# A change to a kernel

A Trainium2 kernel in raw Bass. Each change is traced through the code before it is run; then its result is given, and at the end why.

## The inputs

From the reference program:

~~~python
D_MODEL = 1024
BATCH = 1
SEQ = 256
DEPTH = 2
DEC_BATCH = 1
DEC_SEQ = 64
PAST_LEN = 512
CHUNK = 64
N_A_LAYERS = DEPTH // 2
N_B_LAYERS = DEPTH - N_A_LAYERS
N_DENSE = (DEPTH + 1) // 2
N_MOE = DEPTH // 2
GDN_HEADS = 8
GDN_DK = 128
GDN_DV = 128
GDN_QK_W = GDN_HEADS * GDN_DK
GDN_V_W = GDN_HEADS * GDN_DV
GDN_CONV_DIM = 2 * GDN_QK_W + GDN_V_W
GDN_IN_W = GDN_CONV_DIM + GDN_V_W + 2 * GDN_HEADS
CONV_W = 4
FOX_HEADS = 16
FOX_HEAD_DIM = D_MODEL // FOX_HEADS
FOX_W = FOX_HEADS * FOX_HEAD_DIM
KV_PROJ_W = 2 * FOX_W + FOX_HEADS
Q_BLOCK = 128
D_FF = 2816
N_EXPERTS = 8
TOP_K = 2
D_FF_EXPERT = 2816
NORM_EPS = 1e-6
kernel_name = "yoco_gdn_fox_stream_step"
~~~

The reference program's inputs, by name, type and shape:

~~~text
x_prompt: float32 [1, 256, 1024]
x_sample: float32 [1, 64, 1024]
c_prompt: float32 [1, 1024]
c_sample: float32 [1, 1024]
cache_k: float32 [1, 512, 16, 64]
cache_v: float32 [1, 512, 16, 64]
cache_logf: float32 [1, 512, 16]
state_delta: float32 [1, 1, 8, 128, 128]
state_conv: float32 [1, 1, 3, 3072]
ada_w: float32 [2, 1024, 6144]
ada_b: float32 [2, 6144]
pre_mix_g: float32 [2, 1024]
post_mix_g: float32 [2, 1024]
pre_ffn_g: float32 [2, 1024]
post_ffn_g: float32 [2, 1024]
gdn_w_in: float32 [1, 1024, 4112]
gdn_conv_w: float32 [1, 4, 3072]
gdn_a_log: float32 [1, 8]
gdn_dt_bias: float32 [1, 8]
gdn_o_gain: float32 [1, 128]
gdn_w_out: float32 [1, 1024, 1024]
kv_norm_g: float32 [1024]
kv_ada_w: float32 [1024, 2048]
kv_ada_b: float32 [2048]
kv_w: float32 [1024, 2064]
kv_b_f: float32 [16]
fox_w_q: float32 [1, 1024, 1024]
fox_w_o: float32 [1, 1024, 1024]
ffn_w_gate: float32 [1, 1024, 2816]
ffn_w_up: float32 [1, 1024, 2816]
ffn_w_down: float32 [1, 2816, 1024]
moe_router_w: float32 [1, 1024, 8]
moe_router_b: float32 [1, 8]
moe_w_gate: float32 [1, 8, 1024, 2816]
moe_w_up: float32 [1, 8, 1024, 2816]
moe_w_down: float32 [1, 8, 2816, 1024]
~~~

## The kernel

This version passes the check below. Parts that the changes do not touch are left out, as marked.

~~~python
import numpy as np
import concourse.bass as bass
import concourse.mybir as mybir
from concourse.alu_op_type import AluOpType as ALU
from contextlib import ExitStack
F32 = mybir.dt.float32
F32R = mybir.dt.float32r
I32 = mybir.dt.int32
U32 = mybir.dt.uint32
ACT = mybir.ActivationFunctionType
AX = mybir.AxisListType
P = 128
D = 1024
KT = D // P
TP, TS = 256, 64
T = TP + TS
STREAMS = ((0, TP), (TP, TS))
TOKEN_TILES = ((0, 128), (128, 128), (256, 64))
PAST = 512
H, DK = 8, 128
GC = 2 * H + H // 2
QKV_T = 3 * H
# ... lines 23 to 26 left out
FT = FF // P
NE = 8
EPS = 1e-6
SLAB = 2048
RAW = 6
SPL = 3
# ... lines 33 to 36 left out
C_AT = 6
N_ADA = 6 * KT
ADA_GROUP = 8
ADA_ORDER = (0, 1, 2, 5, 6, 3, 4)
# ... lines 41 to 43 left out
        self.sem, self.n = sem, 0
    def take(self, count):
        before = self.n
        self.n += count
        return before
class Serial:
    def __init__(self, sem):
        self.sem, self.n = sem, 0
    def on(self, eng):
        def run(ins):
            ins.then_inc(self.sem, 1)
            self.n += 1
            eng.wait_ge(self.sem, self.n)
# ... lines 57 to 59 left out
def hbm_outputs(nc):
    out, order = {}, []
# ... lines 62 to 71 left out
UP_SLABS, DOWN_SLABS = 2 * sum(KT * n // SLAB for _, n in CHUNKS), FF // 256
# ... lines 73 to 76 left out
    for c, (c0, n) in enumerate(CHUNKS):
# ... lines 78 to 82 left out
UP = up_slabs()
def moe_parts(i, e, j):
    if j < UP_SLABS:
        _, name, k0, kts, c0, n = UP[j]
# ... lines 87 to 91 left out
    slabs, first = [], {}
    def cols(w, c0, n, kts=KT, k0=0):
# ... lines 94 to 117 left out
def ada_slabs(i):
    def wide(w, c0, c1):
        w = w.rearrange("(k p) n -> p k n", p=P)
# ... lines 121 to 131 stand in the diff
    return order
class Kernel:
    def __init__(self, nc, ctx, i, o):
        self.nc, self.ctx, self.i, self.o = nc, ctx, i, o
        self.slabs, self.first = slab_list(i)
# ... lines 137 to 141 left out
        self.place = {item: p for p, item in enumerate(self.ring)}
        sb = self.sb
        self.raw = sb("raw", [P, RAW, SLAB])
# ... lines 145 to 152 left out
        self.mod = sb("mod", [P, 2 * N_ADA + 2 * KT, 2])
        self.vec_b = sb("vec_b", [P, 89])
        self.coef = sb("coef", [P, KT, 2])
# ... lines 156 to 159 left out
        self.ps = [ctx.enter_context(nc.psum_tensor(f"bank{b}", [P, 512], F32)) for b in range(8)]
        self.raw_full = [self.sem(f"raw_full{s}") for s in range(RAW)]
        self.raw_split = self.sem("raw_split")
        self.hi_ready = self.sem("hi_ready")
        self.split_read = self.sem("split_read")
# ... lines 165 to 170 stand in the diff
        self.sig = {n: Signal(self.sem(f"mix_{n}")) for n in ("scaled", "added", "squared", "summed", "part", "logs", "root", "coef",
                                                              "times", "by_act", "by_dve", "hi", "lo", "crossed", "grown", "old", "turned", "copied")}
        self.rstd = self.x_flat[:, KT * T:KT * T + T]
        self.coef_next = sb("coef_next", [P, KT, 2])
        self.vec_a = self.x_flat[:, KT * T + T + 8:KT * T + T + 120]
        self.ada_sum = self.x_flat[:, KT * T + T + 120:KT * T + T + 128]
        self.mask = self.y_flat[:, KT * T:KT * T + 2 * P]
        self.stores = [self.sem("stores")]
# ... lines 179 to 182 left out
    def sb(self, name, shape, dt=F32):
        return self.ctx.enter_context(self.nc.sbuf_tensor(name, shape, dt))
    def sem(self, name):
        return self.ctx.enter_context(self.nc.semaphore(name))
    def split_buffers(self, stack, name):
        self.w_hi, self.w_lo = (stack.enter_context(self.nc.sbuf_tensor(f"{part}_{name}", [P, SPL, SLAB], F32R, side="right", align_bytes=128))
# ... lines 189 to 196 left out
    def slot(self, n):
        return self.at(n) % RAW
# ... lines 199 to 201 left out
    def load_next(self, sp):
# ... lines 203 to 210 left out
        else:
            for words, cols, kts, src in self.slabs[n]:
                width = sum(part[1] for part in self.slabs[n])
                sp.dma_start(self.slab_view(self.raw, p % RAW, words, cols, kts, width), src).then_inc(full, 16)
        self.loaded += 1
    def load_through(self, sp, p):
        while self.loaded <= min(p, len(self.ring) - 1):
            self.load_next(sp)
# ... lines 219 to 228 left out
    def split_hi(self, act, n):
        words = self.used(n)
        act.wait_ge(self.raw_full[self.slot(n)], self.full_count(n))
        if n >= SPL:
            act.wait_ge(self.split_read, n - SPL + 1)
        act.activation(self.halves_of(n)[0][:, 0:words], self.raw[:, self.slot(n), 0:words], ACT.Copy).then_inc(self.hi_ready, 1)
    def split_lo(self, dve, n):
        words = self.used(n)
        dve.wait_ge(self.raw_full[self.slot(n)], self.full_count(n))
        dve.wait_ge(self.hi_ready, n + 1)
        w_hi, w_lo = self.halves_of(n)
        dve.tensor_tensor(w_lo[:, 0:words], self.raw[:, self.slot(n), 0:words], w_hi[:, 0:words], ALU.subtract).then_inc(self.raw_split, 1)
    def ahead_hi(self, act, upto):
        while self.next_hi <= upto and self.next_hi < self.split_limit:
            self.split_hi(act, self.next_hi)
            self.next_hi += 1
    def ahead_lo(self, dve, upto):
        while self.next_lo <= upto and self.next_lo < self.split_limit:
            self.split_lo(dve, self.next_lo)
            self.next_lo += 1
    def ada_load(self, sp, n):
        if n >= 2 * SPL:
            sp.wait_ge(self.ada_read, n - 2 * SPL + 1)
        sp.dma_start(self.ada_ring[n % (2 * SPL)], self.ada_src[n]).then_inc(self.ada_full[n % (2 * SPL)], 16)
    def ada_tile(self, n):
        if ("ada", n) in self.place:
            return self.raw[:, self.place["ada", n] % RAW, :].rearrange("p (k n) -> p k n", n=512)
        return self.ada_ring[n % (2 * SPL)]
    def ada_arrived(self, pe, n):
        if ("ada", n) in self.place:
# ... lines 259 to 265 stand in the diff
        self.ada_first = groups[0]
        self.ada_total = len(groups) * (ADA_GROUP + 1)
        self.ada_done = {"pe": 0, "act": 0, "dve": 0}
    def ada_unit(self, eng, count):
        for _ in range(min(count, self.ada_total - self.ada_done[eng])):
# ... lines 271 to 273 left out
            yield g, j, g * ADA_GROUP + j
            if j == ADA_GROUP and count < ADA_GROUP:
                return
    def ada_pe(self, pe, count=1):
# ... lines 278 to 285 stand in the diff
                                     self.c_pad[:, half * (KT // 2) + q, C_AT - 2 * block:C_AT - 2 * block + 32],
                                     self.ada_tile(n)[:, q, :], start=(j == 0), stop=(j == ADA_GROUP - 1))
                last.then_inc(self.ada_read, 1)
            else:
                pe.wait_ge(self.ada_copied, g + 1)
                for q in range(4):
# ... lines 292 to 297 stand in the diff
                act.wait_ge(self.ada_read, n)
                act.activation(self.ada_rows[:], self.ada_banks(g)[0][:], ACT.Copy).then_inc(self.ada_copied, 1)
    def ada_dve(self, dve, count=1):
        for g, j, n in self.ada_unit("dve", count):
            if j == ADA_GROUP:
                dve.wait_ge(self.ada_turned, g + 1)
                tiles = slice(16 * ADA_ORDER[g], 16 * ADA_ORDER[g] + 16)
                mod = self.mod[:, tiles, :].rearrange("p (j q) s -> p q j s", q=4)
                bias = self.vec_a[:, tiles].rearrange("p (j q) -> p q j", q=4).unsqueeze(3).to_broadcast([P, 4, 4, 2])
                got = self.ada_banks(g)[1][:, 0:32].rearrange("p (q j s) -> p q j s", q=4, j=4)
                dve.tensor_tensor(mod, got, bias, ALU.add).then_inc(self.ada_kept, 1)
    def three(self, pe, out, w_hi, w_lo, x_hi, x_lo, start, stop):
        pe.matmul(out, w_hi, x_hi, start=start, stop=False)
        pe.matmul(out, w_hi, x_lo, start=False, stop=False)
        return pe.matmul(out, w_lo, x_hi, start=False, stop=stop)
# ... lines 313 to 315 left out
    def x_normed(self, kt, s):
        return self.ps[1 + kt // 2][:, kt % 2 * TP:kt % 2 * TP + TP] if s == 0 else self.ps[5][:, kt * TS:(kt + 1) * TS]
# ... lines 318 to 323 left out
SH_M, SC_M, GT_M, SH_F, SC_F, GT_F = range(6)
KV_MOD = N_ADA
def setup_phase(k):
    nc, i = k.nc, k.i
    x_tok = k.y_tok
    with nc.sbuf_tensor("row_squares", [P, D], F32) as row_squares, \
            nc.sbuf_tensor("rows_a", [112, P], F32) as rows_a, \
            nc.sbuf_tensor("rows_b", [89, P], F32) as rows_b, \
            nc.sbuf_tensor("conv_rows", [7, QKV_T * P], F32) as conv_rows, \
            nc.sbuf_tensor("block_masks", [P, 6, P], F32) as masks, \
            nc.sbuf_tensor("x_squares", [P, 3], F32) as ss, nc.sbuf_tensor("x_diag", [P, 3, P], F32) as diag, \
            nc.semaphore("rows_in") as rows_in, nc.semaphore("first_in") as first_in, nc.semaphore("x_root") as root, nc.semaphore("x_diag_ready") as diag_ready, \
            nc.semaphore("small_in") as small_in, nc.semaphore("const_ready") as const_ready, \
            nc.semaphore("turned") as turned, nc.semaphore("copied") as copied, \
            nc.semaphore("c_cleared") as cleared, nc.semaphore("c_ready") as cond_ready, nc.Block() as block:
        conds, first, loads, late = [], [], [], []
# ... lines 340 to 377 left out
        turns.append(([rows_a[:]], 112, k.vec_a[:].unsqueeze(1)))
        turns.append(([conv_rows[:, q * P:(q + 1) * P] for q in range(QKV_T)], 7, k.conv_cols[:]))
# ... lines 380 to 390 stand in the diff
            pool.memset(k.ones[:], 1.0)
            pool.memset(k.eps[:], EPS)
# ... lines 393 to 401 left out
            for n in range(6):
                size = 1 << n
                m = masks[:, n, :].rearrange("p (j r) -> p j r", r=2 * size)
                blocks, first, low = P // (2 * size), (size, 0)[n == 0], (1, -1)[n == 0]
# ... lines 406 to 414 left out
        def _(pe):
            def turn(n):
                ins, width, _ = turns[n]
                if n >= 2:
                    pe.wait_ge(copied, n - 1)
                for q, src in enumerate(ins):
                    last = pe.transpose(k.ps[6 + n % 2][:, q * width:(q + 1) * width], src, k.ident[0:src.shape[0], 0:src.shape[0]])
                last.then_inc(turned, 1)
            pe.wait_ge(const_ready, 1)
# ... lines 424 to 434 stand in the diff
                    out = k.x_normed(kt, t // 2)[:, t0 % TP:t0 % TP + nt]
                    pe.matmul(out, x_tok[0:nt, t, kt * P:(kt + 1) * P], diag[0:nt, t, 0:nt], start=True, stop=True)
# ... lines 437 to 444 stand in the diff
            for dst, src in conds:
                act.dma_start(dst, src).then_inc(rows_in, 16)
# ... lines 447 to 450 left out
            act.wait_ge(copied, 1)
# ... lines 452 to 459 left out
                if t < 2:
                    run(last)
# ... lines 462 to 471 stand in the diff
            dve.memset(k.c_pad[:], 0.0).then_inc(cleared, 1)
            dve.wait_ge(const_ready, 1)
            run = k.dve_chain.on(dve)
            for rs in (slice(0, TS), slice(TS, P)):
# ... lines 476 to 479 left out
            def copy(n):
                ins, width, dst = turns[n]
                dve.wait_ge(turned, n + 1)
                src = k.ps[6 + n % 2][:, 0:len(ins) * width].rearrange("p (q n) -> p q n", n=width)
# ... lines 484 to 490 stand in the diff
            last.then_inc(diag_ready, 1)
            for n in range(n_first, len(turns)):
                copy(n)
            dve.wait_ge(const_ready, 2)
# ... lines 495 to 503 stand in the diff
        self.residual, self.rstd = residual, k.rstd
        self.k_coef = k.coef_next if residual else k.coef
        take = {n: s.take for n, s in k.sig.items()}
        self.coef0, self.times0 = take["coef"](1), take["times"](KT // 2)
# ... lines 508 to 511 left out
        self.hi, self.lo = hi, lo
        return self
    def ready(self, pe, kt):
        pe.wait_ge(self.k.sig["lo"].sem, self.lo0 + kt + 1)
    def scaled(self, pe, kt):
        sig = self.k.sig
        if kt in BY_ACT:
            pe.wait_ge(sig["by_act"].sem, self.by_act0 + BY_ACT.index(kt) + 1)
        else:
            pe.wait_ge(sig["by_dve"].sem, self.by_dve0 + kt - len(BY_ACT) + 1)
    def scale_act(self, act, kt):
        k, sig = self.k, self.k.sig
        act.wait_ge(sig["times"].sem, self.times0 + kt // 2 + 1)
        for s, (c0, n) in enumerate(STREAMS):
            last = act.activation(k.yT[:, kt, c0:c0 + n], k.yT[:, kt, c0:c0 + n], ACT.Identity,
                                  scale=self.k_coef[:, kt, s:s + 1], bias=self.shift[:, kt, s:s + 1])
        last.then_inc(sig["by_act"].sem, 1)
    def scale_dve(self, dve, kt):
        k, sig = self.k, self.k.sig
        dve.wait_ge(sig["times"].sem, self.times0 + kt // 2 + 1)
        for s, (c0, n) in enumerate(STREAMS):
            last = dve.tensor_scalar(k.yT[:, kt, c0:c0 + n], k.yT[:, kt, c0:c0 + n], self.k_coef[:, kt, s:s + 1],
                                     self.shift[:, kt, s:s + 1], ALU.mult, ALU.add)
        last.then_inc(sig["by_dve"].sem, 1)
# ... lines 536 to 541 left out
        dve.tensor_tensor(self.k_coef[:], self.k_coef[:], self.gain.unsqueeze(2).to_broadcast([P, KT, 2]), ALU.mult).then_inc(k.sig["coef"].sem, 1)
    def early_act(self, act):
        act.wait_ge(self.k.sig["coef"].sem, self.coef0 + 1)
        for kt in BY_ACT:
# ... lines 546 to 550 left out
        dve.wait_ge(self.k.sig["coef"].sem, self.coef0 + 1)
        for kt in range(len(BY_ACT), KT):
            self.scale_dve(dve, kt)
    def act(self, act):
        k, sig = self.k, self.k.sig
        act.wait_ge(sig["coef"].sem, self.coef0 + 1)
# ... lines 557 to 560 left out
                act.wait_ge(sig["by_act"].sem, self.by_act0 + BY_ACT.index(kt) + 1)
            else:
                act.wait_ge(sig["by_dve"].sem, self.by_dve0 + kt - len(BY_ACT) + 1)
            act.activation(self.hi[:, kt, :], k.yT[:, kt, :], ACT.Copy).then_inc(sig["hi"].sem, 1)
        self.scale_act(act, 0)
        high(0)
        for kt in range(1, KT):
# ... lines 568 to 573 left out
        k, sig = self.k, self.k.sig
        run = k.dve_chain.on(dve)
        def low(kt):
            if self.hi is not None:
                dve.wait_ge(sig["hi"].sem, self.hi0 + kt + 1)
                dve.tensor_tensor(self.lo[:, kt, :], k.yT[:, kt, :], self.hi[:, kt, :], ALU.subtract).then_inc(sig["lo"].sem, 1)
# ... lines 580 to 590 left out
        dve.wait_ge(sig["coef"].sem, self.coef0 + 1)
        for kt in range(len(BY_ACT), KT):
            self.scale_dve(dve, kt)
        for kt in range(4, KT):
# ... lines 595 to 605 left out
        self.k, self.src, self.hi, self.lo = k, src, hi, lo
        self.hi0, self.lo0 = k.sig["hi"].take(KT), k.sig["lo"].take(KT)
    def ready(self, pe, kt):
        pe.wait_ge(self.k.sig["lo"].sem, self.lo0 + kt + 1)
    def act(self, act):
        for kt in range(KT):
            act.activation(self.hi[:, kt, :], self.src[:, kt, :], ACT.Copy).then_inc(self.k.sig["hi"].sem, 1)
    def dve(self, dve):
        for kt in range(KT):
            dve.wait_ge(self.k.sig["hi"].sem, self.hi0 + kt + 1)
            dve.tensor_tensor(self.lo[:, kt, :], self.src[:, kt, :], self.hi[:, kt, :], ALU.subtract).then_inc(self.k.sig["lo"].sem, 1)
def mixed_phase(k, n0, n_slabs, n_k, x_hi, x_lo, gate, gain, sums, renewal, row_out=None, modulation=False):
    nc, sig = k.nc, k.sig
# ... lines 619 to 621 left out
    take = {n: sig[n].take for n in sig}
# ... lines 623 to 629 left out
    with nc.Block() as block:
        cross_sum, grown_sum, old_sum, cross = (sums[:, n, 0:T] for n in range(4))
        grown = (sums[:, 4, 0:T], sums[:, 5, 0:T])
# ... lines 633 to 639 left out
                sp.wait_ge(sig["copied"].sem, copied0 + QKV_T // 4)
# ... lines 641 to 649 left out
        def _(pe):
            def bank_free(tile):
# ... lines 652 to 654 left out
                pe.wait_ge(sig["old"].sem, old0 + 2 * KT - 1)
# ... lines 656 to 664 left out
            dense_tiles(k, pe, n0, n_slabs, n_k, x_hi, x_lo, k.ps[0:6], bank_free, half_done=sig["part"].sem, last_slab=old_sums,
                        aside=begin_modulation if modulation else None)
# ... lines 667 to 670 left out
            pe.matmul(sum_bank, k.ones[:], k.squares[:, (KT - 1) % 2, :], start=False, stop=True).then_inc(sig["part"].sem, 1)
            modulate(2 if row_out is None else 1)
            pe.wait_ge(sig["crossed"].sem, crossed0 + KT)
            pe.matmul(cross_bank, k.ones[:], cross_sum, start=True, stop=True)
            pe.wait_ge(sig["grown"].sem, grown0 + KT - 1)
            pe.matmul(grown_bank, k.ones[:], grown_sum, start=True, stop=True).then_inc(sig["part"].sem, 1)
            modulate(3)
        @block.scalar
        def _(act):
            def stats(t):
                bank = k.ps[t % 6]
                if t == KT - 2:
                    act.wait_ge(sig["part"].sem, part0 + 1)
# ... lines 684 to 688 left out
                    act.wait_ge(sig["old"].sem, old0 + 2 * KT - 1)
# ... lines 690 to 694 left out
                    act.wait_ge(sig["grown"].sem, grown0 + t - 2)
# ... lines 696 to 702 left out
                act.activation(k.yT[:, kt, :] if kt else old_sum, k.xT[:, kt, :], ACT.Square).then_inc(sig["old"].sem, 1)
            act.wait_ge(sig["coef"].sem, coef0 + 1)
# ... lines 705 to 712 left out
            act.wait_ge(sig["part"].sem, part0 + 2)
            run(act.activation(r_y, sum_bank, ACT.Ln, scale=1.0 / D, bias=k.eps[:]))
            act.activation(r_y, r_y, ACT.Exp, scale=-0.5).then_inc(sig["root"].sem, 1)
            act.wait_ge(sig["crossed"].sem, crossed0 + KT + 1)
# ... lines 717 to 719 left out
        def _(dve):
            run = k.dve_chain.on(dve)
            def sum_up(t):
# ... lines 723 to 729 left out
                    dve.tensor_tensor(cross_sum, k.yT[:, t, :], k.xT[:, t, :], ALU.mult).then_inc(sig["crossed"].sem, 1)
                else:
                    dve.wait_ge(sig["crossed"].sem, crossed0 + t)
                    run(dve.tensor_tensor(cross, k.yT[:, t, :], k.xT[:, t, :], ALU.mult))
                    dve.tensor_tensor(cross_sum, cross_sum, cross, ALU.add).then_inc(sig["crossed"].sem, 1)
                if t:
                    dve.wait_ge(emptied, emptied0 + 2 * t + 2)
                    if t >= 2:
                        dve.wait_ge(sig["grown"].sem, grown0 + t - 1)
                    dve.tensor_tensor(grown_sum, grown_sum, grown[t % 2], ALU.add).then_inc(sig["grown"].sem, 1)
            renewal.coefs(dve)
            dve.tensor_tensor(k.coef[:], gate, gain.unsqueeze(2).to_broadcast([P, KT, 2]), ALU.mult).then_inc(sig["coef"].sem, 1)
            for s in range(n_slabs):
# ... lines 743 to 746 left out
                if s == 0 and row_out is not None:
                    for q in range(QKV_T // 4):
                        rows = slice(32 * (q % 4), 32 * (q % 4) + 6)
                        dve.tensor_copy(row_out[rows, q // 4, :], k.ps[6 + q // 4][rows, :]).then_inc(sig["copied"].sem, 1)
                if s == 0:
                    for kt in range(1, KT):
                        dve.wait_ge(sig["old"].sem, old0 + KT + kt - 1)
                        dve.tensor_tensor(old_sum, old_sum, k.yT[:, kt, :], ALU.add).then_inc(sig["old"].sem, 1)
# ... lines 755 to 757 left out
            run(add_residual(k, dve, run, slice(0, 2)))
            dve.wait_ge(sig["part"].sem, part0 + 3)
            run(dve.tensor_tensor(cross, grown_bank, r_y, ALU.mult))
            run(dve.scalar_tensor_tensor(cross, cross_bank, 2.0, cross, ALU.mult, ALU.add))
# ... lines 762 to 768 stand in the diff
        pe.wait_ge(k.raw_split, m + 1)
        w_hi, w_lo = (k.half_view(half, 256, n_k[g]) for half in k.halves_of(m))
        if g == 0:
            bank_free(2 * group)
            bank_free(2 * group + 1)
        if last_slab is not None and s == n_slabs - 1:
            last_slab()
        steps = [(half, q) for half in range(2) for q in range(n_k[g])]
        if x_ready is not None and s == 0:
            steps = [(half, q) for q in range(n_k[g]) for half in range(2)]
        for half, q in steps:
# ... lines 780 to 791 stand in the diff
        if s == 1 and step == 2 * KT - 1:
            k.ada_pe(pe, 1)
    return after
def conv_phase(k, h32, h_hi, h_lo, qkv, z_silu, last_rows, lnb, g):
    nc, n0, n_slabs = k.nc, k.first["w_in"], 16
    scale, shift = k.mod_tiles(0, SC_M), k.mod_tiles(0, SH_M)
    hi_done, lo_done = k.sig["hi"].sem, k.sig["lo"].sem
    hi0, lo0 = k.sig["hi"].take(KT), k.sig["lo"].take(KT)
    scaled, scaled0 = k.sig["scaled"].sem, k.sig["scaled"].take(KT)
    with nc.sbuf_tensor("xp", [P, 4, T + 6], F32) as xp, nc.sbuf_tensor("conv_acc", [P, 2, T + 3], F32) as acc, \
            nc.semaphore("z_ready") as z_ready, \
# ... lines 803 to 809 stand in the diff
        GATES_AT = 4
        @block.sync
        def _(sp):
            for n in range(n0 + 3, n0 + n_slabs):
# ... lines 814 to 818 left out
        def _(pe):
            def bank_free(tile):
                if tile - 6 >= QKV_T:
                    pe.wait_ge(z_ready, tile - 5 - QKV_T)
                elif tile >= 6:
                    pe.wait_ge(xp_ready, tile - 5)
            def gate_products(s, step):
                if not GATES_AT <= s < GATES_AT + 2:
                    return
                n = 2 * KT * (s - GATES_AT) + step
# ... lines 829 to 834 stand in the diff
                                     stop=(kt == KT - 1))
                else:
                    part = group - 2
                    rows, hs = slice(TS * part, TS * part + TS), slice(4 * part, 4 * part + 4)
# ... lines 839 to 846 stand in the diff
        def _(act):
            def silu(t):
                act.wait_ge(conv_done, t + 1)
                act.activation(qkv[:, t, 0:TP], acc[:, t % 2, 0:TP], ACT.Silu)
                act.activation(qkv[:, t, TP:T], acc[:, t % 2, TP + 3:T + 3], ACT.Silu).then_inc(silu_done, 1)
# ... lines 852 to 871 stand in the diff
                    finish(s - 1)
                k.ahead_hi(act, n0 + s + AHEAD)
# ... lines 874 to 877 left out
                if s == GATES_AT + 3:
                    chain = k.act_chain.on(act)
                    act.wait_ge(a_ready, 1)
# ... lines 881 to 884 left out
                    act.activation(ta[:].rearrange("p a j -> p (a j)"), ta[:].rearrange("p a j -> p (a j)"), ACT.Ln, bias=1.0).then_inc(exp_ready, 1)
            finish(n_slabs - 1)
        @block.vector
        def _(dve):
            def conv(t):
                dve.wait_ge(xp_ready, t + 1)
# ... lines 891 to 895 left out
                for tap in range(1, CONV):
                    dve.wait_ge(conv_step, 3 * t + tap)
                    ins = dve.scalar_tensor_tensor(a, x[:, tap:tap + T + 3], w[:, tap:tap + 1], a, ALU.mult, ALU.add)
                    ins.then_inc(conv_step if tap < CONV - 1 else conv_done, 1)
            run = k.dve_chain.on(dve)
            run(dve.tensor_scalar(k.coef[:], scale, 1.0, None, ALU.add))
            run(dve.tensor_tensor(k.coef[:], k.coef[:], k.gain("pre_mix").unsqueeze(2).to_broadcast([P, KT, 2]), ALU.mult))
# ... lines 903 to 914 stand in the diff
                if s >= 1:
                    for t in (2 * s - 2, 2 * s - 1):
                        if t < QKV_T:
                            conv(t)
                if s == GATES_AT + 2:
                    dve.wait_ge(ba_done, 1)
                    run(dve.tensor_copy(lnb[:], psum[:, 0, :]))
                    dve.tensor_tensor(g[:], psum[:, 1, :], k.dt_bias[:], ALU.add).then_inc(a_ready, 1)
                if s == GATES_AT + 4:
                    dve.wait_ge(exp_ready, 1)
                    run(dve.tensor_scalar(lnb[:], ta[:, 0, :], -1.0, None, ALU.mult))
                    run(dve.scalar_tensor_tensor(g[:], g[:], 0.0, ta[:, 1, :], ALU.max, ALU.add))
                    run(dve.tensor_tensor(g[:], g[:], k.a_log[:], ALU.mult))
# ... lines 928 to 938 stand in the diff
def unit_phase(k, qkv):
    nc, pieces = k.nc, 2 * H * T // 512
    flat = qkv[:, 0:2 * H, :].rearrange("p t n -> p (t n)")
    sig = k.sig
# ... lines 943 to 946 left out
    with nc.sbuf_tensor("unit_sq", [P, 4, 512], F32) as sq, nc.sbuf_tensor("unit_inv", [P, pieces, 512], F32) as inv, \
# ... lines 948 to 953 left out
        def _(act):
            act.preload_act_table_set(LOG_EXP)
            for j in range(pieces):
                act.wait_ge(summed, summed0 + j + 1)
                act.activation(inv[:, j, :], k.ps[1 + j % 4][:], ACT.Ln, bias=k.eps[:]).then_inc(logs, 1)
# ... lines 959 to 963 left out
        def _(pe):
            for j in range(pieces):
# ... lines 966 to 968 left out
                pe.matmul(k.ps[1 + j % 4][:], k.ones[:], sq[:, j % 4, :], start=True, stop=True).then_inc(summed, 1)
            k.ada_pe(pe, 5)
        @block.vector
        def _(dve):
# ... lines 973 to 981 left out
            k.ada_dve(dve, 5)
LEVELS = 5
def delta_phase(k, qkv, lnb, g, oT, z_silu, hi, lo, last_rows):
    nc, i, o = k.nc, k.i, k.o
    HALF = P // 2
    scratch = k.raw[:].rearrange("p a n -> p (a n)")
    def words(a, n):
        return scratch[:, a:a + n]
    with ExitStack() as mem:
        def sb(name, shape):
            return mem.enter_context(nc.sbuf_tensor(name, shape, F32))
        def sem(name):
            return mem.enter_context(nc.semaphore(name))
# ... lines 995 to 1013 left out
        p_done, w_ready, xy_done, xy_ready = (sem(n) for n in ("p_done", "w_ready", "xy_done", "xy_ready"))
# ... lines 1015 to 1018 left out
        sig = k.sig
# ... lines 1020 to 1025 left out
        hi_done, hi_done0 = sig["hi"].sem, sig["hi"].take(5)
        lo_done, lo_done0 = sig["lo"].sem, sig["lo"].take(5)
        n_out = k.first["w_out"]
        block = mem.enter_context(nc.Block())
        b = k.ps
        U = (0, 1, 2)
        S = 2
# ... lines 1033 to 1058 left out
        def by64(bank, nh=H):
# ... lines 1060 to 1089 left out
        def _(pe):
# ... lines 1091 to 1148 left out
            def product(j):
# ... lines 1150 to 1157 left out
                bank = by64(p_bank(j))
# ... lines 1159 to 1178 left out
            def off(c):
                pe.wait_ge(xy_ready, item(LEVELS, c) + 1)
                bank = by64((b[7], b[2])[c])
# ... lines 1182 to 1184 left out
            def join(c):
                pe.wait_ge(join_ready, c + 1)
                pe.wait_ge(w_ready, len(steps))
                bank = by64((b[1], b[7])[c])
# ... lines 1189 to 1279 left out
            for half in range(2):
                for h in range(4 * half, 4 * half + 4):
                    bank = by128((b[1], b[7])[half])
# ... lines 1283 to 1570 left out
def copy_phase(k, n0, n_slabs, n_k, x_hi, x_lo, dst, scale=1.0, renewal=None, rows=None, caches=None, modulation=False):
# ... lines 1572 to 1630 left out
    nc, n0, n_slabs = k.nc, k.first["ffn_up"], FT
# ... lines 1632 to 1691 left out
    nc, n0, n_slabs = k.nc, k.first["kv_w2"], 4
# ... lines 1693 to 1698 left out
        turned, turned0 = k.sig["turned"].sem, k.sig["turned"].take(8)
        copied, copied0 = k.sig["copied"].sem, k.sig["copied"].take(8)
# ... lines 1701 to 1833 left out
        self.first, self.rest = first, rest
# ... lines 1835 to 1839 left out
        c0 = (p0 - 2) % FPAIRS
        for part, rs in enumerate((slice(0, FD), slice(FD, P))):
# ... lines 1842 to 1851 left out
        self.turned, self.copied = k.sig["turned"].sem, k.sig["copied"].sem
        self.turned0, self.copied0 = k.sig["turned"].take(6), k.sig["copied"].take(6)
    def pe(self, pe, n):
        t, half = divmod(n, 2)
# ... lines 1856 to 1862 left out
        t, half = divmod(n, 2)
# ... lines 1864 to 1892 left out
        def sem(name):
            return mem.enter_context(nc.semaphore(name))
# ... lines 1895 to 1898 left out
        turned, turned_copied, mixed = sem("p_turned"), sem("p_copied"), sem("mixed")
# ... lines 1900 to 1902 left out
        block = mem.enter_context(nc.Block())
# ... lines 1904 to 1998 left out
                def take(out, scores, bias, so_far, lowest):
                    return dve.tensor_tensor_reduce(out, scores, bias, -1.0, so_far, ALU.add, ALU.min, lowest)
# ... lines 2001 to 2087 left out
        run, mask = self.k.pool_chain.on(pool), self.mask
        run(pool.memset(self.v_new[TS:P, 2, :], 0.0))
        run(pool.memset(mask[:], 0.0))
        run(pool.affine_select(out=mask[:, P:2 * P], in_=mask[:, P:2 * P], compare_op=ALU.is_ge, fill=MASKED, base=0,
                               pattern=[[-1, P]], channel_multiplier=1))
# ... lines 2093 to 2097 left out
def moe_phase(k, mem, renewal, h32, h_tok, row, w, idx_f, idx, rounds, slots, scattered_in, y_in, final, gates_ready):
# ... lines 2099 to 2111 left out
    with ExitStack() as sems:
        def sem(name):
            return sems.enter_context(nc.semaphore(name))
# ... lines 2115 to 2246 left out
        def _(pe):
# ... lines 2248 to 2319 left out
            def run_round(r):
# ... lines 2321 to 2366 left out
                for t, (t0, nt) in enumerate(TOKEN_TILES):
                    for n in range(2):
                        c = slice(512 * n, 512 * n + 512)
                        bank = (G, TB, Y)[t][n][0:nt, :]
# ... lines 2371 to 2681 left out
def build(nc, i, o):
    ctx = ExitStack()
    with ctx:
# ... lines 2685 to 2687 left out
        k.c_pad = ctx.enter_context(nc.sbuf_tensor("c_pad", [P, KT, 32 + C_AT], F32))
# ... lines 2689 to 2693 left out
        k.masks = early.enter_context(nc.sbuf_tensor("masks", [P, 6, TS], F32))
        k.tri_half = early.enter_context(nc.sbuf_tensor("tri_half", [P, TS], F32))
        k.neg_mask = early.enter_context(nc.sbuf_tensor("neg_mask", [P, TS], F32))
        k.conv_cols = early.enter_context(nc.sbuf_tensor("conv_cols", [P, QKV_T, 7], F32))
        split = ctx.enter_context(ExitStack())
# ... lines 2699 to 2705 stand in the diff
            return tuple(stack.enter_context(nc.sbuf_tensor(f"{name}_{part}", [P, tiles, T], F32R)) for part in ("hi", "lo"))
        with ExitStack() as gdn:
            def sb(name, shape, dt=F32):
                return gdn.enter_context(nc.sbuf_tensor(name, shape, dt))
            with nc.sbuf_tensor("z_silu", [P, H, T], F32) as z_silu:
# ... lines 2711 to 2713 left out
            with nc.sbuf_tensor("qkv", [P, QKV_T, T], F32) as qkv:
                pass
            sb("q_place", [P, H, T])
            o_hi = sb("o_hi", [P, H, T], F32R)
            sb("v_place", [P, H, T])
# ... lines 2719 to 2725 stand in the diff
                k.ada_buffers(ring, "delta")
                k.ada_units(range(1, ADA_EARLY))
                unit_phase(k, qkv)
# ... lines 2729 to 2739 left out
        with ExitStack() as s:
            a_hi, a_lo = parts(s, "ffn_act", FT)
            with ExitStack() as s2:
                h_hi, h_lo = parts(s2, "h_ffn0")
# ... lines 2744 to 2746 left out
            mixed_phase(k, k.first["ffn_down"], 12, [8, 8, 6], a_hi, a_lo, k.mod_tiles(0, GT_F), k.gain("post_ffn", 0),
                        s.enter_context(nc.sbuf_tensor("ffn_sums", [P, 6, T], F32)), to_kv, modulation=True)
        slots = nc.dram_tensor("slot_rows_far", (NE * SLOTS, D), F32).ap()
        with ExitStack() as s:
            def sb(name, shape, dt=F32):
                return s.enter_context(nc.sbuf_tensor(name, shape, dt))
            h_hi, h_lo = parts(s, "h_one")
# ... lines 2754 to 2783 left out
        with ExitStack() as s:
            def sb(name, shape, dt=F32):
                return s.enter_context(nc.sbuf_tensor(name, shape, dt))
# ... lines 2787 to 2793 left out
def kernel(**inputs):
# ... lines 2795 to 2799 left out
    got = run_bass_kernel_spmd(nc, [{f"in_{name}": a for name, a in arrays.items()}], core_ids=[0]).results[0]
    order = [("y", 0), ("y", 1)] + [(name, s) for s in range(2) for name in ("k", "v", "logf", "delta", "conv")]
    return tuple(got[f"out_{name}{s}"] for name, s in order)
~~~

## The check

Each version is built for the chip and then run in the instruction-level simulator with its race detector on. The run must end, and the outputs must be finite and agree with the reference within bounds. A version can fail by a data race, a semaphore race, a deadlock, NaN or inf, wrong values, a read of memory that it has not written, or a refusal by the build. The simulator fills memory that was never written with NaN and refuses most reads of bytes that still belong to an earlier tile. The race detector takes semaphore waits and drains, with what follows from them, as order. Queue order serves between TensorE's matmuls and transposes, except in the row-tile case below; on another engine it does not order a compute instruction's write after an earlier compute instruction's read, whatever the distance. It also counts as data races, when nothing orders them, two engines on one PSUM bank and 32-partition quadrant, reads included; two matmuls from different row tiles of one tiling mode into one bank and quadrant; and two Pool instructions in which different Q7 cores both read or both write the same 16 partitions, the cores being counted from each operand's start partition. A wait on an engine's compute instruction covers its earlier compute instructions. Most reads of SBUF or PSUM bytes last written under another tensor's name are refused, padding included.

## Change 1, to the kernel above

~~~diff
--- before.py
+++ after.py
@@ -121,11 +121,15 @@
         return [w[:, k0:k0 + KT // 2, c:c + 512] for c in range(c0, c1, 512) for k0 in (0, KT // 2)]
     ada = i["ada_w"]
     every = wide(ada[0], 0, 6 * D) + wide(i["kv_ada_w"], 0, 2 * D) + wide(ada[1], 0, 6 * D)
-    return [every[ADA_GROUP * g + j] for g in ADA_ORDER for j in range(ADA_GROUP)]
+    return [every[ADA_GROUP * g + first_block(g, j)] for g in ADA_ORDER for j in range(ADA_GROUP)]
+def first_block(g, j):
+    return (j + ADA_GROUP // 2) % ADA_GROUP if g == 0 else j
 def ring_order(first, n_slabs):
     before = {first["ffn_up"] + AHEAD: ADA_EARLY, first["kv_w"] + AHEAD: ADA_EARLY + 1}
     order = []
     for n in range(n_slabs):
+        if n == first["w_in"] + 1:
+            order += [("ada", j) for j in range(ADA_GROUP // 2, ADA_GROUP)]
         if n in before:
             order += [("ada", ADA_GROUP * before[n] + j) for j in range(ADA_GROUP)]
         order.append(("w", n))
@@ -165,6 +169,7 @@
         self.ada_full = [self.sem(f"ada_full{s}") for s in range(2 * SPL)]
         self.ada_read = self.sem("ada_read")
         self.ada_copied, self.ada_turned, self.ada_kept = self.sem("ada_copied"), self.sem("ada_turned"), self.sem("ada_kept")
+        self.scale_copied, self.scale_turned = self.sem("scale_copied"), self.sem("scale_turned")
         self.dve_chain = Serial(self.sem("dve_chain"))
         self.act_chain = Serial(self.sem("act_chain"))
         self.pool_chain = Serial(self.sem("pool_chain"))
@@ -259,7 +264,7 @@
             p = self.place["ada", n]
             pe.wait_ge(self.raw_full[p % RAW], self.full_at(p))
         else:
-            pe.wait_ge(self.ada_full[n % (2 * SPL)], 16 * (n // (2 * SPL) + 1))
+            pe.wait_ge(self.ada_full[n % (2 * SPL)], 16 * sum(("ada", m) not in self.place for m in range(n % (2 * SPL), n + 1, 2 * SPL)))
     def ada_banks(self, g):
         return (self.ps[0], self.ps[0]) if g < ADA_EARLY else (self.ps[4], self.ps[7])
     def ada_units(self, groups):
@@ -278,8 +283,8 @@
         for g, j, n in self.ada_unit("pe", count):
             if j < ADA_GROUP:
                 self.ada_arrived(pe, n)
-                if j == 0 and g:
-                    pe.wait_ge(self.ada_kept, g)
+                if j == 0 and g > 1:
+                    pe.wait_ge(self.ada_kept, g - 1)
                 block, half = divmod(j, 2)
                 for q in range(KT // 2):
                     last = pe.matmul(self.ada_banks(g)[0][32 * q:32 * q + 32, :],
@@ -292,6 +297,32 @@
                     last = pe.matmul(self.ada_banks(g)[1][:, 8 * q:8 * q + 8], self.ada_rows[:, q * P:(q + 1) * P], self.ada_sum[:],
                                      start=True, stop=True)
                 last.then_inc(self.ada_turned, 1)
+    def first_pe(self, pe, n):
+        part, j = divmod(n, ADA_GROUP // 2)
+        block, half = divmod(first_block(0, n), 2)
+        bank = (self.ps[0], self.ps[7])[part]
+        self.ada_arrived(pe, n)
+        for q in range(KT // 2):
+            last = pe.matmul(bank[32 * q:32 * q + 32, :], self.c_pad[:, half * (KT // 2) + q, C_AT - 2 * block:C_AT - 2 * block + 32],
+                             self.ada_tile(n)[:, q, :], start=(j == 0), stop=(j == ADA_GROUP // 2 - 1))
+        last.then_inc(self.ada_read, 1)
+    def first_turn(self, pe, part):
+        pe.wait_ge((self.scale_copied, self.ada_copied)[part], 1)
+        bank = (self.ps[0], self.ps[6])[part]
+        for q in range(4):
+            last = pe.matmul(bank[:, 8 * q:8 * q + 8], self.ada_rows[:, q * P:(q + 1) * P], self.ada_sum[:], start=True, stop=True)
+        last.then_inc((self.scale_turned, self.ada_turned)[part], 1)
+    def first_act(self, act, part):
+        act.wait_ge(self.ada_read, (part + 1) * ADA_GROUP // 2)
+        act.activation(self.ada_rows[:], (self.ps[0], self.ps[7])[part][:], ACT.Copy).then_inc((self.scale_copied, self.ada_copied)[part], 1)
+    def first_dve(self, dve, part):
+        dve.wait_ge((self.scale_turned, self.ada_turned)[part], 1)
+        bank, blocks = (self.ps[0], self.ps[6])[part], (slice(2, 4), slice(0, 2))[part]
+        tiles = slice(4 * blocks.start, 4 * blocks.stop)
+        mod = self.mod[:, tiles, :].rearrange("p (j q) s -> p q j s", q=4)
+        bias = self.vec_a[:, tiles].rearrange("p (j q) -> p q j", q=4).unsqueeze(3).to_broadcast([P, 4, 2, 2])
+        got = bank[:, 0:32].rearrange("p (q j s) -> p q j s", q=4, j=4)[:, :, blocks, :]
+        return dve.tensor_tensor(mod, got, bias, ALU.add)
     def ada_act(self, act, count=1):
         for g, j, n in self.ada_unit("act", count):
             if j == ADA_GROUP:
@@ -380,11 +411,9 @@
         n_first = 7
         @block.sync
         def _(sp):
-            for n in range(ADA_GROUP - 1):
+            for n in range(ADA_GROUP // 2):
                 k.ada_load(sp, n)
-            k.load_through(sp, 0)
-            k.ada_load(sp, ADA_GROUP - 1)
-            k.load_through(sp, 2)
+            k.load_through(sp, 3)
         @block.gpsimd
         def _(pool):
             run = k.pool_chain.on(pool)
@@ -424,11 +453,13 @@
             pe.wait_ge(rows_in, 16 * len(conds))
             turn(0)
             pe.wait_ge(cond_ready, 1)
-            k.ada_pe(pe, 2)
+            for n in range(2):
+                k.first_pe(pe, n)
             pe.wait_ge(first_in, 16 * len(first))
             for n in range(1, n_first):
                 turn(n)
-            k.ada_pe(pe, 2)
+            for n in range(2, 4):
+                k.first_pe(pe, n)
             pe.wait_ge(diag_ready, 1)
             for t, (t0, nt) in enumerate(TOKEN_TILES):
                 for kt in range(KT):
@@ -437,8 +468,7 @@
             pe.wait_ge(small_in, 16 * len(loads))
             for n in range(n_first, len(turns)):
                 turn(n)
-            k.ada_pe(pe, 4)
-            k.ada_pe(pe, 1)
+            k.first_turn(pe, 0)
         @block.scalar
         def _(act):
             run = k.act_chain.on(act)
@@ -462,10 +492,7 @@
             run(last)
             run(act.activation(ss[:], ss[:], ACT.Ln, scale=1.0 / D, bias=k.eps[:]))
             act.activation(ss[:], ss[:], ACT.Exp, scale=-0.5).then_inc(root, 1)
-            k.ahead_hi(act, 0)
-            k.ada_act(act, 4)
-            k.ada_act(act, 4)
-            k.ada_act(act, 1)
+            k.first_act(act, 0)
         @block.vector
         def _(dve):
             dve.memset(ss[:], 1.0)
@@ -484,7 +511,6 @@
                 dve.tensor_copy(dst, src).then_inc(copied, 1)
             for n in range(n_first):
                 copy(n)
-            k.ada_dve(dve, 4)
             dve.wait_ge(root, 1)
             for t in range(3):
                 last = dve.tensor_scalar(diag[:, t, :], k.ident[:], ss[:, t:t + 1], None, ALU.mult)
@@ -495,9 +521,7 @@
             for rs in (slice(0, TS), slice(TS, P)):
                 dve.tensor_tensor(k.masks[rs, :, :], masks[rs, :, rs], k.ident[rs, rs].unsqueeze(1).to_broadcast([TS, 6, TS]), ALU.add)
             dve.wait_ge(copied, len(turns))
-            k.ahead_lo(dve, 0)
-            k.ada_dve(dve, 4)
-            k.ada_dve(dve, 1)
+            run(k.first_dve(dve, 0))
 class Renewal:
     def __init__(self, k, gain, scale, shift, halves=True, residual=True):
         self.k, self.gain, self.scale, self.shift, self.hi, self.lo = k, gain, scale, shift, None, None
@@ -762,7 +786,7 @@
             run(dve.tensor_tensor(cross, cross, r_y, ALU.mult))
             run(dve.tensor_tensor(cross, cross, old_bank, ALU.add))
             dve.tensor_scalar(cross, cross, 0.0, None, ALU.max).then_inc(sig["crossed"].sem, 1)
-def dense_tiles(k, pe, n0, n_slabs, n_k, x_hi, x_lo, banks, bank_free, x_ready=None, aside=None, half_done=None, last_slab=None):
+def dense_tiles(k, pe, n0, n_slabs, n_k, x_hi, x_lo, banks, bank_free, x_ready=None, aside=None, half_done=None, last_slab=None, width=T, close_first=None):
     for s in range(n_slabs):
         group, g = divmod(s, len(n_k))
         m = n0 + s
@@ -780,12 +804,15 @@
             tile, kt, c = 2 * group + half, sum(n_k[:g]) + q, slice(half * P, (half + 1) * P)
             if x_ready is not None and s == half == 0:
                 x_ready(kt)
-            last = k.three(pe, banks[tile % len(banks)][:, 0:T], w_hi[:, q, c], w_lo[:, q, c], x_hi[:, kt, :],
-                           x_lo[:, kt, :], start=(kt == 0), stop=(kt == sum(n_k) - 1))
+            n = width if s or close_first is None else T
+            last = k.three(pe, banks[tile % len(banks)][:, 0:n], w_hi[:, q, c], w_lo[:, q, c], x_hi[:, kt, 0:n],
+                           x_lo[:, kt, 0:n], start=(kt == 0), stop=(kt == sum(n_k) - 1))
             if half_done is not None and s == n_slabs - 1 and half == 0 and q == n_k[g] - 1:
                 last.then_inc(half_done, 1)
             if aside is not None:
                 aside(s, n_k[g] * half + q)
+        if close_first is not None and s == 0:
+            last = close_first(w_hi, w_lo)
         last.then_inc(k.split_read, 1)
 def modulated(k, pe):
     def after(s, step):
@@ -803,7 +830,9 @@
             nc.semaphore("xp_ready") as xp_ready, nc.semaphore("xp_ctx") as xp_ctx, nc.semaphore("conv_done") as conv_done, \
             nc.semaphore("conv_step") as conv_step, nc.semaphore("silu_done") as silu_done, \
             nc.semaphore("rows_kept") as rows_kept, nc.sbuf_tensor("gate_a", [P, 2, GC], F32) as ta, \
-            nc.semaphore("ba_done") as ba_done, nc.semaphore("a_ready") as a_ready, nc.semaphore("exp_ready") as exp_ready, \
+            nc.sbuf_tensor("shift_sums", [P, 4 * H, 2], F32) as bias, nc.semaphore("bias_ready") as bias_ready, \
+            nc.semaphore("shift_kept") as shift_kept, nc.semaphore("shift_hi") as shift_hi, nc.semaphore("shift_lo") as shift_lo, \
+            nc.semaphore("shifted") as shifted, nc.semaphore("ba_done") as ba_done, nc.semaphore("a_ready") as a_ready, nc.semaphore("exp_ready") as exp_ready, \
             nc.Block() as block:
         psum = k.ps[7][:, 0:2 * GC].rearrange("p (two j) -> p two j", two=2)
         wba = k.wba[:].rearrange("p k (two h) -> p k two h", two=2)
@@ -829,6 +858,7 @@
                 group, kt = divmod(n, KT)
                 if n == 0:
                     pe.wait_ge(k.late_in, 16 * len(k.late))
+                    pe.wait_ge(shifted, 1)
                 if group < 2:
                     c = group
                     last = pe.matmul(psum[:, :, H * c:H * c + H], h32[:, kt, P * c:P * c + P], wba[:, kt, :, :], start=(kt == 0),
@@ -839,8 +869,21 @@
                     last = pe.matmul(psum[rows, :, 2 * H:GC], h32[:, kt, TP:T], wba[:, kt, :, hs], start=(kt == 0), stop=(kt == KT - 1))
                 if n == 4 * KT - 1:
                     last.then_inc(ba_done, 1)
+            def beside(s, step):
+                if s == 0 and step in (KT + 1, KT + 3, KT + 5, KT + 6):
+                    k.first_pe(pe, ADA_GROUP // 2 + (step - KT) // 2)
+                gate_products(s, step)
+            def shift_sums(w_hi, w_lo):
+                k.first_turn(pe, 1)
+                pe.wait_ge(shift_lo, 1)
+                for half in range(2):
+                    c = slice(half * P, (half + 1) * P)
+                    for kt in range(KT):
+                        last = k.three(pe, k.ps[half][:, T:T + 2], w_hi[:, kt, c], w_lo[:, kt, c], h_hi[:, kt, T:T + 2], h_lo[:, kt, T:T + 2],
+                                       start=(kt == 0), stop=(kt == KT - 1))
+                return last
             dense_tiles(k, pe, n0, n_slabs, [KT], h_hi, h_lo, k.ps[0:6], bank_free,
-                        lambda kt: pe.wait_ge(lo_done, lo0 + kt + 1), aside=gate_products)
+                        lambda kt: pe.wait_ge(lo_done, lo0 + kt + 1), aside=beside, width=T + 2, close_first=shift_sums)
         def read_before(s):
             return (n0) + s
         @block.scalar
@@ -852,20 +895,28 @@
             def finish(s):
                 act.wait_ge(k.split_read, n0 + s + 1)
                 for t in (2 * s, 2 * s + 1):
+                    last = act.activation(bias[:, t, :], k.ps[t % 6][:, T:T + 2], ACT.Copy)
+                last.then_inc(bias_ready, 1)
+                act.wait_ge(bias_ready, s + 1)
+                for t in (2 * s, 2 * s + 1):
                     bank = k.ps[t % 6]
                     if t < QKV_T:
                         if t >= 4:
                             act.wait_ge(conv_done, t - 3)
                             act.wait_ge(rows_kept, t - 3)
-                        act.activation(xp[:, t % 4, 3:3 + TP], bank[:, 0:TP], ACT.Copy)
-                        act.activation(xp[:, t % 4, TP + 6:T + 6], bank[:, TP:T], ACT.Copy).then_inc(xp_ready, 1)
+                        act.activation(xp[:, t % 4, 3:3 + TP], bank[:, 0:TP], ACT.Identity, bias=bias[:, t, 0:1])
+                        act.activation(xp[:, t % 4, TP + 6:T + 6], bank[:, TP:T], ACT.Identity, bias=bias[:, t, 1:2]).then_inc(xp_ready, 1)
                     else:
-                        act.activation(z_silu[:, t - QKV_T, :], bank[:, 0:T], ACT.Silu).then_inc(z_ready, 1)
+                        for part, (c0, n) in enumerate(STREAMS):
+                            last = act.activation(z_silu[:, t - QKV_T, c0:c0 + n], bank[:, c0:c0 + n], ACT.Silu, bias=bias[:, t, part:part + 1])
+                        last.then_inc(z_ready, 1)
+            k.ahead_hi(act, n0)
             for kt in range(KT):
                 act.wait_ge(scaled, scaled0 + kt + 1)
-                act.activation(h_hi[:, kt, :], h32[:, kt, :], ACT.Copy).then_inc(hi_done, 1)
-                if kt == KT - 2:
-                    k.ahead_hi(act, n0 + 1)
+                act.activation(h_hi[:, kt, 0:T], h32[:, kt, :], ACT.Copy).then_inc(hi_done, 1)
+            k.first_act(act, 1)
+            act.wait_ge(shift_kept, 1)
+            act.activation(h_hi[:, :, T:T + 2], shift, ACT.Copy).then_inc(shift_hi, 1)
             k.ahead_hi(act, n0 + AHEAD - 1)
             for s in range(n_slabs):
                 if s >= 1:
@@ -903,12 +954,16 @@
             for kt in range(KT + 1):
                 if kt < KT:
                     for s, (c0, n) in enumerate(STREAMS):
-                        last = dve.tensor_scalar(h32[:, kt, c0:c0 + n], k.x_normed(kt, s), k.coef[:, kt, s:s + 1],
-                                                 shift[:, kt, s:s + 1], ALU.mult, ALU.add)
+                        last = dve.tensor_scalar(h32[:, kt, c0:c0 + n], k.x_normed(kt, s), k.coef[:, kt, s:s + 1], None, ALU.mult)
                     last.then_inc(scaled, 1)
+                if kt == 1:
+                    k.ahead_lo(dve, n0)
                 if kt:
                     dve.wait_ge(hi_done, hi0 + kt)
-                    dve.tensor_tensor(h_lo[:, kt - 1, :], h32[:, kt - 1, :], h_hi[:, kt - 1, :], ALU.subtract).then_inc(lo_done, 1)
+                    dve.tensor_tensor(h_lo[:, kt - 1, 0:T], h32[:, kt - 1, :], h_hi[:, kt - 1, 0:T], ALU.subtract).then_inc(lo_done, 1)
+            k.first_dve(dve, 1).then_inc(shift_kept, 1)
+            dve.wait_ge(shift_hi, 1)
+            dve.tensor_tensor(h_lo[:, :, T:T + 2], shift, h_hi[:, :, T:T + 2], ALU.subtract).then_inc(shift_lo, 1)
             k.ahead_lo(dve, n0 + AHEAD - 1)
             for s in range(n_slabs):
                 k.ahead_lo(dve, n0 + s + AHEAD)
@@ -928,11 +983,22 @@
                     run(dve.tensor_scalar(g[:], g[:], -1.0, None, ALU.mult))
         @block.gpsimd
         def _(pool):
-            for t in range(QKV_T):
+            def context(t):
                 if t >= 4:
                     pool.wait_ge(conv_done, t - 3)
                 pool.memset(xp[:, t % 4, 0:3], 0.0)
                 pool.tensor_copy(xp[:, t % 4, TP + 3:TP + 6], k.conv_cols[:, t, 4:7]).then_inc(xp_ctx, 1)
+            for t in range(4):
+                context(t)
+            pool.wait_ge(lo_done, lo0 + KT)
+            pool.wait_ge(shift_kept, 1)
+            for kt in range(KT):
+                for s, (c0, n) in enumerate(STREAMS):
+                    last = pool.tensor_scalar(h32[:, kt, c0:c0 + n], h32[:, kt, c0:c0 + n], shift[:, kt, s:s + 1], None, ALU.add)
+            last.then_inc(shifted, 1)
+            for t in range(QKV_T):
+                if t >= 4:
+                    context(t)
                 pool.wait_ge(xp_ready, t + 1)
                 pool.tensor_copy(last_rows[:, t, 0:3], xp[:, t % 4, TP:TP + 3])
                 pool.tensor_copy(last_rows[:, t, 3:6], xp[:, t % 4, T + 3:T + 6]).then_inc(rows_kept, 1)
@@ -2699,7 +2765,6 @@
         k.split_buffers(split, "in")
         right = ctx.enter_context(ExitStack())
         k.ada_buffers(right, "start")
-        k.ada_units([0])
         setup_phase(k)
         right.close()
         def parts(stack, name, tiles=KT):
@@ -2719,7 +2784,7 @@
             with nc.sbuf_tensor("lnb", [P, GC], F32) as lnb, nc.sbuf_tensor("g", [P, GC], F32) as g:
                 with ExitStack() as s:
                     h32 = k.yT
-                    h_hi, h_lo = parts(s, "h_mix0")
+                    h_hi, h_lo = (s.enter_context(nc.sbuf_tensor(f"h_mix0_{part}", [P, KT, T + 4], F32R)) for part in ("hi", "lo"))
                     conv_phase(k, h32, h_hi, h_lo, qkv, z_silu, last_rows, lnb, g)
                 split.close()
                 ring = gdn.enter_context(ExitStack())
~~~

### Trace

1. Hunks, in order.
- `ada_slabs`/`first_block`: group 0 is read scale first. `ring_order`: ada 4..7 enter the raw ring before slab `w_in`+1.
- Two semaphores, `scale_copied` and `scale_turned`.
- `ada_arrived`: the count skips placed tiles. `ada_pe`: waits for `ada_kept` g-1, only when g > 1.
- New `first_pe/turn/act/dve` use ps[0], ps[7], ps[6], `ada_rows`, `mod`.
- Setup: four ring loads, raw places 0..3, only the scale half; slab 0 is no longer split there.
- `dense_tiles`: `width`, `close_first`.
- Conv: `bias` tile, five semaphores, h32 unshifted, shift as two extra columns; Pool adds the shift to h32.
- Build: `ada_units([0])` goes; h_mix0 becomes T+4 wide.

2. Block arithmetic. `first_block(0, n)` gives 4,5,6,7,0,1,2,3. `first_pe(0)`: block 2, half 0, window 2..33 of `c_pad`, so c (at column 6) lands on row 4. n=3: block 3, half 1, row 6. n=4..7: blocks 0 and 1, rows 0 and 2. `first_dve` part 0 uses tiles 8:16 and `[:, :, 2:4, :]`; part 1 uses tiles 0:8 and 0:2. These match SC_M=1 and SH_M=0, and the source uses the same permutation.

3. Ring counts. Does the delta ring still wait for right values? n=8, slot 2: m=2,8 give 32. n=10, slot 4: m=4 is placed, so 16, and slot 4 was never loaded before. n=12, slot 0: m=0,6,12 with 6 placed gives 32. n=13 gives 32. Each equals the loads really made, so the new sum closes it.

4. Raw ring. Taking `w_in` first at slab 0, as the old `load_through(sp, 0)` with `ahead_hi(act, 0)` shows, places are w0, ada4..7, w1, w2. Setup loads 0..3. Place 4 must come from conv's sync loop over `n0 + 3` on; its body is left out, as are the waits in `load_next`. If it loads through the place of n, the first trip covers places 4..7, where w2 needs w0's slot and w3 needs ada4's, both released during slab 0. No circular need appears in the printed lines.

5. Setup PSUM. `first_pe` 0..3 fills ps[0], four quadrants each with start at j=0 and stop at j=3. `first_act(0)` waits for `ada_read` 4. `first_turn(0)` overwrites ps[0] only after `scale_copied`; DVE reads after `scale_turned`. Turns use ps[6] and ps[7], x_normed ps[1..5]. `vec_a` is complete by `dve.wait_ge(copied, len(turns))`. The result is chained with `run`, and conv reads scale in a later Block.

6. Does `ada_rows` outlive `right.close()`? Its allocation is left out. Old code used `ada_act` in the later `modulated` and modulation work, where tiles come from raw and the delta ring's stack has closed, which points to a longer life than the ring. No fault can be drawn from it. `c_pad` is on `ctx`; `vec_a` and `ada_sum` are in `x_flat`.

7. Slab 0 on PE. Steps run q outer, half inner; `beside` fires at steps 9, 11, 13, 14, so (step-8)//2 = 0,1,2,3 and n = 4,5,6,7. All go to ps[7], which setup has finished with. Does tile 1 in ps[1] overwrite x_normed kt 0,1 too soon? Its first matmul follows `lo_done` lo0+1. DVE issues the scaling of kt=1 before h_lo of kt=0, and that wait covers earlier DVE instructions. Closed; the inserted `ahead_lo` does not move that order.

8. Cycle around the shift. PE after step 14: `ada_read` 8. ACT has done eight hi copies, then `first_act(1)` gives `ada_copied` 1. PE `first_turn(1)` writes ps[6], `ada_turned` 1. DVE `first_dve(1)` gives `shift_kept`; ACT writes h_hi columns 320:322, `shift_hi`; DVE writes h_lo, `shift_lo`; PE continues. DVE reaches this point after all h_lo, which needs only `hi_done`. ACT's `ahead_hi(act, n0)` comes before its loop, so DVE's `ahead_lo` at kt=1 meets `hi_ready`. The chain advances.

9. `shift_sums` starts ps[0] and ps[1] again at 320:322. Does that start damage columns 0:320? The Trainium skill, on PSUM, says a first matmul clears written bits over the bank but not data; those groups have stopped, so sums stand. Later slabs use 322 columns, 1288 bytes, inside a 2 KiB bank. The last of these matmuls increments `split_read`, covering all of slab 0.

10. `finish(s)`. It waits for `split_read` s+1, copies both bias pairs, increments and waits `bias_ready` s+1, then uses them. s=0: tiles 0,1; s=11: 22,23; s=12 to 15: z, last tile 31 inside 4H=32. PE reuse: tile 6 waits `xp_ready` 1, tile 30 waits `z_ready` 1; both increments follow the bias copy on ACT. Identity and Silu with a `[P,1]` bias are the form scale*in+bias of the Trainium skill's ScalarE page.

11. Algebra. h32 without shift times W, plus W·shift per stream, gives the old product; columns 320 and 321 are streams 0 and 1, matching `bias[:, t, 0:1]` and `1:2`. Gates need the shifted h32: Pool adds it after `lo_done` lo0+8, which transitively covers ACT's hi reads, and after `shift_kept`. PE waits `shifted` at s=4 before reading.

12. Pool order. Contexts 0..3 come first, then the shift, then per t≥4 `context(t)` before `xp_ready` t+1. Conv needs contexts in the same order as before. All Pool operands start at partition 0, so cores do not cross. The tensor_scalar is SBUF only.

13. ps[6] and ps[7] afterwards. Gates write ps[7] at s=4; ACT's read ended before `ada_copied`, which PE waited for. ps[6] is read once by DVE and has no other printed use in this phase.

14. Later groups. `ada_kept` now lags by one: g=1 waits none (the conv Block lies between), g=2 waits 1. `ada_copied` and `ada_turned` keep g+1, because part 1 raises each to 1. Any other waiter on `ada_kept` is not printed. Delta reuses raw as scratch, and w_out now starts four places later; the lines that relate slots to scratch are left out.

15. Space: h_mix0 grows 2·8·4·4 = 256 bytes per partition, bias 256. Columns 322..323 are never read. `first_act(1)` reads all of ps[7], which four quadrants of 512 columns fill.

16. Weighing. No printed line shows a fault. The riskiest new access is the in-place Pool add on h32, closed by `pool.wait_ge(lo_done, lo0 + KT)` and `pe.wait_ge(shifted, 1)`. What remains open is unseen ring code, where a hang or a race in delta would appear. The forecast is a pass.

Verdict before the run: it passes the check (chance of passing: 71 in 100).

### Result

The version failed with a data race.

~~~text
RaceCondition: Single-core race (core 0)
WRITE(raw) without proper synchronization with prior op WRITE(raw) which is Activation instruction #277, but this WRITE is only synchronized with Activation instructions through #275. The current op is SDMA packets on HWDGE queue of SP (qSPDynamicHW) engines 0,1,2,3,4,5,6,7,8,9,10,11,12,13,14,15 (#70 on engine 0).
Prior Instruction I-3937 : ACT Activation out=[dt.float32@raw_set+5632:[[12288, 128], [1, 256]]] in=[dt.float32@bank4_set:[[512, 128], [1, 256]], 0, 1, 0] func=ActivationFunctionType.Copy  update:S[xy_ready]++1
Current Instruction I-2348 :  SP DMACopy wait:S[raw_split]>=11 out=[dt.float32@raw_set+4096:[[12288, 128], [256, 8], [1, 256]]] in=[dt.float32@in_gdn_w_out_set:[[1024, 128], [131072, 8], [1, 256]]] queue=qSPDynamicHW mode=Copy oob_is_err=True cce_op=AluOpType.bypass single_packet=False ant_dge_precooked=True  update:S[raw_full2]+=16
~~~

## Why change 1 failed

Another version passed the same check. Against the failing version (the hunks that bear on the fault; 8 others are left out):

~~~diff
--- before.py
+++ after.py
@@ -1052,6 +1056,7 @@
     HALF = P // 2
     scratch = k.raw[:].rearrange("p a n -> p (a n)")
     def words(a, n):
+        a = (a + SLAB * (k.slot(k.first["w_out"]) - k.first["w_out"])) % (RAW * SLAB)
         return scratch[:, a:a + n]
     with ExitStack() as mem:
         def sb(name, shape):
~~~

`delta_phase` uses the weight ring as scratch: `scratch = k.raw[:].rearrange("p a n -> p (a n)")`, and `words(a, n)` returns fixed offsets. `slot(n)` is `self.at(n) % RAW`, with RAW 6. `order += [("ada", j) for j in range(ADA_GROUP // 2, ADA_GROUP)]` puts four tiles ahead of every later weight. Four is not a multiple of six, so the w_out slabs change slots while the scratch stays.

The message fits. Its load fills words 4096 to 6143, slot 2 (SLAB 2048), and waits `raw_split` >= 11. Weight 10, now at place 14, is that slot's previous tenant; place 20 is then weight 16, the first of w_out, formerly in slot 16 % 6 = 4. That wait frees the slot from weight 10 only. I-3937 writes words 5632 to 5887, inside it, and the load is ordered with Activation only through #275, not #277.

The repair's line in `words` rotates the scratch by 2 - 16 = -14 slabs, four modulo six: 5632 becomes 1536, in slot 0. That restores the old layout relative to w_out, a cure.

By the Trainium skill, engines are independent and unordered access to the same memory is a real hazard. A chip could lose scratch or weight words (not run).

The trace in hindsight. Step 14 stood at the place and left it: "Delta reuses raw as scratch, and w_out now starts four places later; the lines that relate slots to scratch are left out." It treated the relation as unknowable, and step 16 then forecast a pass. Step 16 named a race in delta as still open, yet claimed that no printed line shows a fault. The printed `return scratch[:, a:a + n]` contains no slot, and `self.at(n) % RAW` moves with the inserted places; 4 % 6 is not 0. A layout fixed in words against a ring turned by four slots was enough to expect a collision, though the individual offsets and load waits are not printed. Step 16's choice of the Pool add as the riskiest access was therefore wrong: the risk lay in an unchanged phase. The counts in steps 3 and 4 hold, with w2 at place 6 and w3 at place 7. No second fault was named.

To carry over. When a change inserts entries into a ring of slots, take the shift modulo the ring size and check every later phase that addresses that ring's memory by fixed offsets, even where the diff does not touch it.
